# A change to a kernel

A Trainium2 kernel in Tile for eight cores. Each change is traced through the code before it is run; then its result is given, and at the end why.

## The inputs

From the reference program:

~~~python
D_MODEL = 2048
BATCH = 1
SEQ = 512
DEPTH = 1
ATTN_HEADS = 8
ATTN_QK_DIM = 64
ATTN_V_DIM = 2 * ATTN_QK_DIM
ATTN_QK_WIDTH = ATTN_HEADS * 2 * ATTN_QK_DIM
ATTN_WIDTH = ATTN_HEADS * ATTN_V_DIM
Q_BLOCK = 128
MLSTM_HEADS = 4
MLSTM_QK_DIM = 128
MLSTM_V_DIM = 256
MLSTM_QK_WIDTH = MLSTM_HEADS * MLSTM_QK_DIM
MLSTM_WIDTH = MLSTM_HEADS * MLSTM_V_DIM
CONV_WIDTH = 4
CHUNK = 64
N_MEM = 256
CROSS_HEADS = 4
CROSS_HEAD_DIM = 128
CROSS_WIDTH = CROSS_HEADS * CROSS_HEAD_DIM
D_FF = 4 * D_MODEL
EPS = 1e-6
IN_WIDTHS = (ATTN_QK_WIDTH, ATTN_QK_WIDTH, ATTN_WIDTH, 2 * MLSTM_QK_WIDTH, MLSTM_WIDTH, MLSTM_WIDTH, MLSTM_HEADS, MLSTM_HEADS, D_MODEL, D_MODEL)
IN_WIDTH = sum(IN_WIDTHS)
kernel_name = "hybrid_diffattn_mlstm_gated_block"
_drawn_inputs = setup_float32
def setup_float32(seed: int = 0) -> dict:
    key = jax.random.key(0)
    ks = iter(jax.random.split(key, 40))
    f32 = jnp.float32
    def normal(shape, scale):
        return jax.random.normal(next(ks), shape, f32) * scale
    def gain(shape):
        return 1.0 + normal(shape, 0.02)
    L = DEPTH
    return {
        "x": normal((BATCH, SEQ, D_MODEL), 1.0),
        "mem": normal((BATCH, N_MEM, D_MODEL), 1.0),
        "norm_mix": gain((L, D_MODEL)),
        "w_in": normal((L, D_MODEL, IN_WIDTH), D_MODEL ** -0.5),
        "b_igate": normal((L, MLSTM_HEADS), 0.1),
        "b_fgate": jnp.broadcast_to(jnp.linspace(3.0, 6.0, MLSTM_HEADS, dtype=f32), (L, MLSTM_HEADS)) + normal((L, MLSTM_HEADS), 0.1),
        "conv_w": normal((L, CONV_WIDTH, 2 * MLSTM_QK_WIDTH), CONV_WIDTH ** -0.5),
        "conv_b": normal((L, 2 * MLSTM_QK_WIDTH), 0.02),
        "lam_q1": normal((L, ATTN_QK_DIM), 0.1),
        "lam_k1": normal((L, ATTN_QK_DIM), 0.1),
        "lam_q2": normal((L, ATTN_QK_DIM), 0.1),
        "lam_k2": normal((L, ATTN_QK_DIM), 0.1),
        "attn_norm": gain((L, ATTN_V_DIM)),
        "mlstm_norm": gain((L, MLSTM_WIDTH)),
        "w_attn_br": normal((L, ATTN_WIDTH, D_MODEL), ATTN_WIDTH ** -0.5),
        "w_mlstm_br": normal((L, MLSTM_WIDTH, D_MODEL), MLSTM_WIDTH ** -0.5),
        "w_out": normal((L, D_MODEL, D_MODEL), D_MODEL ** -0.5),
        "norm_cross": gain((L, D_MODEL)),
        "norm_mem": gain((L, D_MODEL)),
        "w_cq": normal((L, D_MODEL, CROSS_WIDTH), D_MODEL ** -0.5),
        "w_ckv": normal((L, D_MODEL, 2 * CROSS_WIDTH), D_MODEL ** -0.5),
        "w_co": normal((L, CROSS_WIDTH, D_MODEL), CROSS_WIDTH ** -0.5),
        "norm_mlp": gain((L, D_MODEL)),
        "w_up": normal((L, D_MODEL, D_FF), D_MODEL ** -0.5),
        "w_down": normal((L, D_FF, D_MODEL), D_FF ** -0.5),
        "norm_final": gain((D_MODEL,)),
    }
def setup_float32(seed=0):
    import zlib
    import numpy as np
    out = dict(_drawn_inputs(seed))
    spreads = {}
    factors = {'norm_mix': 3.127,
     'b_igate': 64.0,
     'conv_b': 8.0,
     'lam_k1': 8.0,
     'lam_q2': 8.0,
     'attn_norm': 7.312,
     'mlstm_norm': 8.0,
     'norm_cross': 8.0,
     'norm_mem': 8.0,
     'norm_mlp': 9.848,
     'norm_final': 7.45}
    for name, (base, spread) in spreads.items():
        noise = np.random.default_rng([zlib.crc32(name.encode()), seed]).standard_normal(out[name].shape)
        drawn = base * np.exp(spread * noise) if base else spread * noise
        out[name] = __import__('jax').numpy.asarray(drawn.astype(out[name].dtype))
    for name, factor in factors.items():
        out[name] = (out[name] * factor).astype(out[name].dtype)
    return out
def setup_inputs():
    return {k: jnp.asarray(v).astype(jnp.bfloat16) for k, v in setup_float32(0).items()}
~~~

## The kernel

This version passes the check below. Parts that the changes do not touch are left out, as marked.

~~~python
from contextlib import ExitStack, contextmanager
import numpy as np
import concourse.bass as bass
import concourse.tile as tile
from concourse import mybir
F = mybir.ActivationFunctionType
A = mybir.AluOpType
AX = mybir.AxisListType
BF = mybir.dt.bfloat16
FH = mybir.dt.float16
F32 = mybir.dt.float32
D, S, NK = 2048, 512, 16
EPS = 1e-6
ALL8 = ("core_a", "core_b", "hbm")
G8 = [list(range(8))]
NEG = -1.0e30
O_AQ, O_AK, O_AV, O_MQK, O_MV, O_MO, O_MI, O_MF, O_GA, O_GM = 0, 1024, 2048, 3072, 4096, 5120, 6144, 6148, 6152, 8200
def input_shard_spec():
    return {
        "conv_w": (None, None, ALL8),
        "conv_b": (None, ALL8),
        "mlstm_norm": (None, ALL8),
        "b_igate": (None, ("core_a", "core_b")),
        "b_fgate": (None, ("core_a", "core_b")),
        "w_attn_br": (None, None, ALL8),
        "w_mlstm_br": (None, None, ALL8),
        "w_out": (None, None, ALL8),
        "w_ckv": (None, None, ALL8),
        "w_co": (None, None, ALL8),
        "w_up": (None, None, ALL8),
        "w_down": (None, None, ALL8),
        "w_cq": (None, ALL8, None),
        "norm_cross": (None, ALL8),
        "norm_mlp": (None, ALL8),
        "norm_final": (ALL8,),
    }
def _tables():
    p = np.arange(128)[:, None]
    c = np.arange(512)[None, :]
    dist = (p + 384 - c).astype(np.float64)
    nb = np.zeros((8, 128, 512), np.float32)
    for h in range(8):
        nb[h] = np.where(dist >= 0, dist * 2.0 ** -(h + 1), -NEG)
    s = np.arange(128)[:, None]
    j = np.arange(128)[None, :]
    mm = np.where(s <= j, 0.0, -NEG).astype(np.float32)
    return nb, mm
def kernel(tc, ins, outs):
    nc = tc.nc
    V, T, SC, P, SY = nc.vector, nc.tensor, nc.scalar, nc.gpsimd, nc.sync
    out = outs[0]
    nbt, mmt = _tables()
    nb_d = nc.inline_tensor(nbt, name="negbias_tab")
    mm_d = nc.inline_tensor(mmt, name="mmask_tab")
    id_d = nc.inline_tensor(np.eye(128, dtype=np.float32), name="ident_tab")
    pid = SY.partition_id()
    vpid = V.partition_id()
    TB = [("xr", 16384, 0, 26), ("wmqk", 4096, 0, 26), ("wv1", 4352, 0, 35), ("waq", 4096, 0, 37), ("wak", 4096, 0, 43), ("wv2", 8192, 0, 58),
          *[(f"fs{i}", 2080, 0, 57) for i in range(4)], ("xT", 16384, 0, 95), ("Rx", 2048, 0, 96), ("negb", 2048, 0, 55),
          ("mmask", 512, 0, 49), ("onesf", 512, 0, 45), ("tri", 512, 0, 40), ("lamv", 512, 0, 40), ("lt", 512, 0, 40), *[(f"cd4{i}", 256, 0, 33) for i in range(4)],
          ("u", 1056, 0, 33), ("mqk", 1024, 0, 39), ("qkA", 8192, 0, 51), ("va", 1024, 0, 62), ("vm1", 1056, 0, 53), ("tho", 1024, 0, 60),
          ("Mx", 2048, 30, 50), *[(f"Md{i}", 512, 30, 50) for i in range(2)], *[(f"pt{i}", 1024, 30, 53) for i in range(4)],
          *[(f"ee{i}", 2048, 30, 52) for i in range(4)], *[(f"pe{i}", 1024, 30, 59) for i in range(4)],
          *[(f"wT{i}", 1024, 30, 62) for i in range(4)], *[(f"dd{i}", 256, 30, 59) for i in range(4)], *[(f"jm{i}", 512, 30, 55) for i in range(2)],
          ("hg", 1024, 40, 65), ("hf", 1024, 40, 61), ("hmT", 1024, 40, 69), ("sqa", 1024, 40, 64), ("attT", 1024, 40, 72), ("attf", 2048, 40, 68),
          ("qT", 1024, 0, 54), ("kT", 1024, 0, 54), ("attA", 8192, 0, 98), ("hmA", 8192, 0, 102),
          ("wga", 8192, 0, 84), ("wgm", 8192, 0, 95), *[(f"tg{i}", 512, 58, 102) for i in range(8)], *[(f"zg{i}", 1024, 58, 96) for i in range(2)],
          ("wab", 4096, 28, 98), ("wmb", 4096, 28, 102), ("wout", 8192, 28, 109), ("wcq", 2048, 28, 111), ("xo", 2048, 28, 80),
          ("memb", 16384, 28, 78), ("wckv", 4096, 28, 78), ("jmm", 2048, 50, 65), ("Rm", 1024, 60, 79), ("ck", 512, 70, 82),
          ("ckA", 4096, 68, 115), ("cv", 2048, 78, 118), ("yA00", 4096, 68, 88), ("yA01", 4096, 68, 91), ("yA10", 4096, 68, 107), ("yA11", 4096, 68, 110),
          ("s1A0", 1024, 68, 95), ("s1A1", 1024, 104, 114), ("cqA0", 2048, 68, 98), ("cqA1", 2048, 104, 116), ("coA0", 2048, 68, 114), ("coA1", 2048, 104, 128),
          *[(f"ya{h}", 2048, 70, 103) for h in range(2)], *[(f"ym{h}{j}", 1024, 70, 103) for h in range(2) for j in range(2)],
          *[(f"yb{h}{j}", 512, 70, 106) for h in range(2) for j in range(2)], ("x1", 4096, 85, 175),
          *[(f"{n}{h}", b, 85, 120) for n, b in (("x1b", 1024), ("sq1", 1024), ("cqS", 2048), ("s1s", 1024), ("s1t", 128), ("cqT", 256), ("cp", 512), ("cpT", 512), ("co", 256), ("cd", 256)) for h in range(2)],
          ("sq2", 2048, 95, 130), *[(f"x2b{h}{j}", 512, 95, 140) for h in range(2) for j in range(2)],
          *[(f"x2A0{j}", 4096, 68, 135) for j in range(2)], *[(f"x2A1{j}", 4096, 104, 160) for j in range(2)],
          ("wup0", 16384, 62, 150), ("wup1", 16384, 66, 160), ("wdn0", 8192, 82, 300), ("wdn1", 8192, 90, 300), ("wdn2", 8192, 100, 300), ("wdn3", 8192, 105, 300),
          *[(f"uA{h}{q}", 8192, (104, 128)[h], 300) for h in range(2) for q in range(4)], *[(f"fA{t}", 4128, 161, 300) for t in range(4)],
          *[(f"rl{i}", 1024, 100, 160) for i in range(2)], *[(f"ub{i}", 1024, 100, 163) for i in range(4)], ("x2t", 4096, 150, 300),
          *[(f"x3{i}", 1024, 161, 300) for i in range(2)], *[(f"pk{i}", 544, 161, 300) for i in range(2)], *[(f"j3{i}", 1024, 161, 300) for i in range(2)],
          *[(f"ob{i}", 4096, 165, 300) for i in range(2)]]
    OFF, placed = {}, []
    for nm, b, t0, t1 in sorted(TB, key=lambda e: (e[1] < 2000, -e[3], -e[1])):
        o = 0
        while True:
            hit = [q for q in placed if q[2] < t1 and t0 < q[3] and q[0] < o + b and o < q[1]]
            if not hit:
                break
            o = max(q[1] for q in hit)
        o = (o + 31) // 32 * 32
        placed.append((o, o + b, t0, t1))
        OFF[nm] = (o, b)
    PLAN_END = max(q[1] for q in placed)
    with ExitStack() as es:
        tpid = T.partition_id()
        cst = es.enter_context(tc.sbuf_pool(name="cst", bufs=1))
        big = es.enter_context(tc.sbuf_pool(name="big", bufs=1))
        pp = es.enter_context(tc.psum_pool(name="pp", bufs=1))
        PB = {"acc": 2, "sp": 2, "ml": 2, "wt": 1, "po": 1}
        cnt = {}
        def pt_(tag, shape=(128, 512), dt=F32):
            return pp.tile(list(shape), dt, name=tag, tag=tag, bufs=PB[tag])
        def acc(shape=(128, 512), dt=F32):
            return pt_("acc", shape, dt)
        def ct(shape, dt=F32, name="c"):
            return cst.tile(list(shape), dt, name=name)
        def sb(name, shape, dt, slot=None):
            return big.tile(list(shape), dt, name=name, offset=OFF[slot or name][0])
        def rot(pre, n, shape, dt):
            i = cnt.get(pre, 0)
            cnt[pre] = i + 1
            return sb(f"{pre}{i % n}", shape, dt)
        def fs():
            return rot("fs", 4, [128, 520], F32)
        def ld(t, src):
            return SY.dma_start(out=t, in_=src)
        w_in = ins["w_in"]
        def wslice(off, width):
            return w_in[0, :, bass.ds(pid * width + off, width)].rearrange("(k p) n -> p k n", p=128)
        def ldk(t, src, n):
            st = t.shape[1] // n
            for q in range(n):
                ld(t[:, q * st:(q + 1) * st, :], src[:, q * st:(q + 1) * st, :])
        xr = sb("xr", [128, 4, D], BF)
        xv = ins["x"][0].rearrange("(t p) f -> p t f", p=128)
        identf = ct([128, 128], F32, "identf")
        g4 = ct([32, 128], BF, "g4")
        ld(identf[:], id_d[:, :])
        SC.dma_start(out=xr[:, :, 0:512], in_=xv[:, :, 0:512])
        for i, nm in enumerate(("norm_mix", "norm_mem")):
            ld(g4[16 * i:16 * i + 16, :], ins[nm][0].rearrange("(k p) -> k p", p=128))
        SC.dma_start(out=xr[:, :, 512:1024], in_=xv[:, :, 512:1024])
        ld(xr[:, :, 1024:1536], xv[:, :, 1024:1536])
        SC.dma_start(out=xr[:, :, 1536:2048], in_=xv[:, :, 1536:2048])
        wmqk = sb("wmqk", [128, NK, 128], BF)
        wv1 = sb("wv1", [128, NK, 136], BF)
        waq = sb("waq", [128, NK, 128], BF)
        wak = sb("wak", [128, NK, 128], BF)
        wv2 = sb("wv2", [128, NK, 256], BF)
        negb = sb("negb", [128, 512], F32)
        cw = ct([128, 4], BF, "cw")
        colsb = ct([128, 4], BF, "colsb")
        gate_b = ct([128, 2], BF, "gate_b")
        lamv = sb("lamv", [128, 4, 64], BF)
        mmask = sb("mmask", [128, 128], F32)
        gmlp_b = ct([128, 4], BF, "gmlp_b")
        gfin = ct([128, 256], BF, "gfin")
        smalls = [(cw[:], ins["conv_w"][0].rearrange("j c -> c j")),
                  (colsb[:, 0:1], ins["conv_b"][0].rearrange("(c o) -> c o", o=1)),
                  (gate_b[:, 0:1], ins["b_igate"][0].partition_broadcast(128)),
                  (gate_b[:, 1:2], ins["b_fgate"][0].partition_broadcast(128)),
                  (mmask[:], mm_d[:, :]),
                  (colsb[:, 1:2], ins["mlstm_norm"][0].rearrange("(c o) -> c o", o=1)),
                  (colsb[:, 2:3], ins["attn_norm"][0].rearrange("(c o) -> c o", o=1)),
                  *[(lamv[:, i, :], ins[nm][0].partition_broadcast(128)) for i, nm in enumerate(("lam_q1", "lam_k1", "lam_q2", "lam_k2"))],
                  (gmlp_b[:, 0:2], ins["norm_mlp"][0].rearrange("(j p) -> p j", p=128)),
                  (gmlp_b[:, 2:4], ins["norm_cross"][0].rearrange("(j p) -> p j", p=128)),
                  (gfin[:], ins["norm_final"][0:256].partition_broadcast(128))]
        def ldi(t, src):
            ld(t, src)
            if smalls:
                ld(*smalls.pop(0))
        for t, off, w0, w1 in ((wmqk, O_MQK, 0, 128), (wv1, O_MV, 0, 128), (wv1, O_MI, 128, 136), (waq, O_AQ, 0, 128), (wak, O_AK, 0, 128)):
            if w0:
                ld(t[:, :, w0:w1], w_in[0, :, off:off + 8].rearrange("(k p) n -> p k n", p=128))
                continue
            for q in range(2):
                ldi(t[:, 8 * q:8 * q + 8, w0:w1], wslice(off, 128)[:, 8 * q:8 * q + 8])
        ld(negb[:], nb_d[bass.ds(pid, 1), :, :].rearrange("o p f -> (o p) f"))
        for q in range(4):
            for c0, off in ((0, O_AV), (128, O_MO)):
                ldi(wv2[:, 4 * q:4 * q + 4, c0:c0 + 128], wslice(off, 128)[:, 4 * q:4 * q + 4])
        wga = sb("wga", [128, NK, 256], BF)
        ldk(wga, wslice(O_GA, 256), 8)
        wgm = sb("wgm", [128, NK, 256], BF)
        ldk(wgm, wslice(O_GM, 256), 8)
        xo = sb("xo", [128, 4, 256], BF)
        ld(xo[:], ins["x"][0, :, bass.ds(pid * 256, 256)].rearrange("(t p) f -> p t f", p=128))
        mbuf = sb("memb", [128, 4, D], BF)
        memr = mbuf[:, 0:2, :]
        memT = mbuf[:, 2:4, :].bitcast(FH).rearrange("p a (b c) -> p (a b) c", c=256)
        mv_ = ins["mem"][0].rearrange("(t p) f -> p t f", p=128)
        for q in range(4):
            ld(memr[:, :, 512 * q:512 * q + 512], mv_[:, :, 512 * q:512 * q + 512])
        wckv = sb("wckv", [128, NK, 128], BF)
        ldk(wckv, ins["w_ckv"][0].rearrange("(k p) n -> p k n", p=128), 4)
        wab = sb("wab", [128, 8, 256], BF)
        ldk(wab, ins["w_attn_br"][0].rearrange("(k p) n -> p k n", p=128), 2)
        wmb = sb("wmb", [128, 8, 256], BF)
        ldk(wmb, ins["w_mlstm_br"][0].rearrange("(k p) n -> p k n", p=128), 2)
        wout = sb("wout", [128, NK, 256], BF)
        ldk(wout, ins["w_out"][0].rearrange("(k p) n -> p k n", p=128), 8)
        wcq = sb("wcq", [128, 2, 512], BF)
        ld(wcq[:], ins["w_cq"][0].rearrange("(k p) n -> p k n", p=128))
        wco = ct([128, 4, 256], BF, "wco")
        ld(wco[:], ins["w_co"][0].rearrange("(k p) n -> p k n", p=128))
        identb = ct([128, 128], BF, "identb")
        V.tensor_copy(identb[:], identf[:])
        identh = ct([128, 128], FH, "identh")
        V.tensor_copy(identh[:], identf[:])
        onesb = ct([128, 128], BF, "onesb")
        V.memset(onesb[:], 1.0)
        onesf = sb("onesf", [128, 128], F32)
        V.memset(onesf[:], 1.0)
        mhalf = ct([128, 8], F32, "mhalf")
        V.memset(mhalf[:], -0.5)
        ET = mybir.EngineType
        start_es = ExitStack()
        start_es.enter_context(tc.manual_schedule(engines={ET.DVE, ET.Activation}))
        def rsq(ss, n, inv, name):
            m = ct([128, n], F32, name + "_m")
            V.tensor_scalar(out=m[:], in0=ss, scalar1=inv, scalar2=EPS, op0=A.mult, op1=A.add)
            r = ct([128, n], F32, name)
            P.tensor_tensor(out=r[:], in0=m[:], in1=mhalf[:, 0:n], op=A.pow)
            return r
        def rsq_g(ss, n, inv, name):
            m = ct([128, n], F32, name + "_m")
            yield DV(n)
            V.tensor_scalar(out=m[:], in0=ss, scalar1=inv, scalar2=EPS, op0=A.mult, op1=A.add)
            r = ct([128, n], F32, name)
            yield PW
            P.tensor_tensor(out=r[:], in0=m[:], in1=mhalf[:, 0:n], op=A.pow)
            return r
# ... lines 224 to 226 left out
        V.tensor_copy(gT[:], gp[:])
        xT = sb("xT", [128, NK, 512], FH)
        ss16 = ct([128, 4, 4], F32, "ss16")
        rots = ["acc", "sp", "ml"]
        warm = ct([128, 1], F32, "warm")
        SC.activation(out=warm[:], in_=mhalf[:, 0:1], func=F.Copy)
        def squares(q):
            for t in range(4):
                src = xr[:, t, q * 512:(q + 1) * 512]
                o = ss16[:, t, q:q + 1]
                j = fs()[:].bitcast(BF)[:, 0:512]
                if t == 0 or (t == 1 and q):
                    SC.activation(out=j, in_=src, func=F.Square, accum_out=o)
                else:
                    V.scalar_tensor_tensor(out=j, in0=src, scalar=1.0, in1=src, op0=A.mult, op1=A.mult, accum_out=o)
        for q in range(4):
            for k in range(4 * q, 4 * q + 4):
# ... lines 244 to 246 left out
                if k % 2 == 0:
                    V.tensor_scalar_mul(out=xT[:, k, :], in0=tp[:], scalar1=gT[:, k:k + 1])
                else:
                    SC.activation(out=xT[:, k, :], in_=tp[:], func=F.Copy, scale=gT[:, k:k + 1])
            if q:
                squares(q - 1)
# ... lines 253 to 258 left out
        def bcast_cols(cols, n, tag):
            pb = pt_(tag, (128, 128 * n))
            for t in range(n):
                T.matmul(pb[:, t * 128:(t + 1) * 128], lhsT=cols[:, t:t + 1].to_broadcast([128, 128]), rhs=identf[:], start=True, stop=True)
            return pb
        Rx = sb("Rx", [128, 512], F32)
        pb = bcast_cols(rx, 4, "wt")
        V.tensor_copy(Rx[:], pb[:])
        cols = ct([128, 4], F32, "cols")
        cwf = ct([128, 4], F32, "cwf")
# ... lines 269 to 281 left out
        class Plan:
            def __init__(self, clock):
                self.free = dict(clock)
                self.ev, self.slots, self.th, self.end, self.lag = {}, {}, [], 0.0, 0.0
            def add(self, prio, gen, ready=0.0):
                t = {"g": gen, "r": ready, "p": prio, "q": None}
                self._next(t)
                self.th.append(t)
            def _next(self, t):
                t["q"] = next(t["g"], None)
            def fork(self, prio, gen):
                self.add(prio, gen, self.end + self.lag)
            def sig(self, key, delay=0.0):
                self.ev[key] = self.end + self.lag + delay
            def rel(self, tag):
                self.slots[tag].append(self.end + self.lag)
            def run_until(self, keys):
                while not keys or not all(k in self.ev for k in keys):
# ... lines 300 to 304 left out
                    c = []
                    for n, t in enumerate(self.th):
                        kind, what = t["q"][:2]
                        if kind == "E":
# ... lines 309 to 331 left out
        S_ = Plan({"PE": 22.0, "DVE": 27.0, "ACT": 25.0, "POOL": 22.0, "DMA": 0.0})
        S_.slots = {"acc": [0.0] * 2, "sp": [0.0] * 2, "ml": [0.0] * 2, "wt": [0.0], "po": [0.0], "pd": [0.0] * 4, "ya": [0.0]}
        S_.ev = {"rx": 27.0, "Rx": 29.0, "x": 22.0}
        sig, rel = S_.sig, S_.rel
        def W(key):
            return ("W", key)
        def Q(tag):
            return ("A", tag)
        def PE(c):
            return ("E", "PE", c)
        def mm(n, cnt=1):
            return PE(cnt * max(0.03, n * 0.000513))
        def DV(n, k=0.00104):
            return ("E", "DVE", 0.07 + n * k)
        def AC(n):
            return ("E", "ACT", 0.1 + n * 0.0009)
        PO, PW = ("E", "POOL", 0.1), ("E", "POOL", 1.0)
        def xsig(key, mb, q=0.35):
            at = max(S_.free["DMA"], S_.end + 0.4)
            S_.free["DMA"] = at + 2.91 * mb
            S_.ev[key] = at + 2.91 * mb + q
        AG = "R p f -> S p R f"
# ... lines 354 to 356 left out
        def exchange(dests):
            with tc.collective(replica_groups=G8, shared_outs=[d[:] for d in dests], sems=len(dests)) as cc:
                for d, s in zip(dests, cc.sems):
                    sem_of[id(d)] = s
                def send(dst, src, pat=AG, kind="repeat"):
                    sm = sem_of[id(dst)]
                    inc = cc.remote_dma_broadcast_einops(dst[:], src, remote_sem=sm, **{kind: pat})
                    cc.wait_inc(sm, inc, acquire=[dst[:]])
                yield send
        def gemm_g(ps, wt, c0, n0=0, n=512):
            for k0 in range(0, NK, 4):
                yield mm(n, 4)
                for k in range(k0, k0 + 4):
                    T.matmul(ps[:], lhsT=wt[:, k, c0:c0 + 128], rhs=xT[:, k, n0:n0 + n], start=(k == 0), stop=(k == NK - 1))
        def gemm_t(ps, wt, t, n):
            for k0 in range(0, NK, 4):
                yield mm(n, 4)
                for k in range(k0, k0 + 4):
                    T.matmul(ps[:], lhsT=xT[:, k, t * 128:(t + 1) * 128], rhs=wt[:, k, :], start=(k == 0), stop=(k == NK - 1))
        def bcast_g(cols, n, pb):
            yield PE(0.27 * n)
            for t in range(n):
                T.matmul(pb[:, t * 128:(t + 1) * 128], lhsT=cols[:, t:t + 1].to_broadcast([128, 128]), rhs=identf[:], start=True, stop=True)
        qkA = sb("qkA", [128, 8, 512], FH)
        attA = sb("attA", [128, 8, 512], FH)
        hmA = sb("hmA", [128, 8, 512], FH)
        ssA = ct([128, 8, 4], F32, "ssA")
        vm1 = sb("vm1", [128, 4, 129], FH)
        gz = ct([128, 4, 8], F32, "gz")
        va = sb("va", [128, 4, 128], FH)
        tho = sb("tho", [128, 4, 128], FH)
        qT = sb("qT", [128, 512], FH)
        kT = sb("kT", [128, 512], FH)
        Mx = sb("Mx", [128, 512], F32)
        acol = ct([128, 4], F32, "acol")
# ... lines 392 to 438 left out
        def conv_g():
# ... lines 440 to 443 left out
            sig("mqk_gemm")
            yield W("Rx")
            yield W("par")
            u = sb("u", [128, 528], FH)
            yield DV(512)
            V.memset(u[:, 0:3], 0.0)
            V.tensor_mul(u[:, 3:515], ps[:], Rx[:])
            rel("acc")
            yield Q("ml")
            pcv = pt_("ml")
            yield mm(512, 4)
            for j in range(4):
                T.matmul(pcv[:], lhsT=cds[j][:], rhs=u[:, j:j + 512], start=(j == 0), stop=(j == 3))
            th = fs()[:].bitcast(FH)[:, 0:512]
            yield AC(512)
            SC.activation(out=th, in_=pcv[:], func=F.Tanh, scale=0.5, bias=hcb[:])
# ... lines 460 to 522 left out
        def v1e_g(t, pv):
            yield W("rx")
            yield DV(60)
            V.tensor_scalar_mul(out=gz[:, t, :], in0=pv[:, 128:136], scalar1=rx[:, t:t + 1])
            sig(f"gz{t}")
            yield AC(160)
            if t == 0:
                P.memset(vm1[:, :, 128:129], 1.0)
            SC.activation(out=vm1[:, t, 0:128], in_=pv[:, 0:128], func=F.Copy, scale=rx[:, t:t + 1])
            rel("sp")
            if t == 3:
                sig("vm1")
# ... lines 535 to 598 left out
        def hm_g():
# ... lines 600 to 622 left out
            yield PO
            snd[0](hmA, hmT[:])
            xsig("hm", 1)
        def aqk_g():
            yield W("mqk_gemm")
            for wt, dst, key in ((waq, qT, "q"), (wak, kT, "k")):
                yield W(f"a{key}go")
                yield Q("acc")
                ps = acc()
                yield from gemm_g(ps, wt, 0)
                S_.fork(0.5, aqke_g(ps, key))
        def aqke_g(ps, key):
            yield W("Rx")
            yield DV(512)
            if key == "q":
                V.scalar_tensor_tensor(out=qT[:], in0=ps[:], scalar=-0.125, in1=Rx[:], op0=A.mult, op1=A.mult)
            else:
                V.tensor_mul(kT[:], ps[:], Rx[:])
            rel("acc")
            sig(key)
        def v2_g():
            yield W("v2go")
            for t in range(4):
                tag = ("acc", "po")[t % 2]
                yield Q(tag)
                pv = pt_(tag, (128, 256))
                yield from gemm_t(pv, wv2, t, 256)
                S_.fork(0.5, v2e_g(t, pv, tag))
                if t == 2:
                    sig("g0go")
        def v2e_g(t, pv, tag):
            yield AC(160)
            SC.activation(out=va[:, t, :], in_=pv[:, 0:128], func=F.Copy, scale=rx[:, t:t + 1])
            yield AC(160)
            SC.activation(out=tho[:, t, :], in_=pv[:, 128:256], func=F.Tanh, scale=rxh[:, t:t + 1])
            rel(tag)
            sig(f"va{t}")
            sig(f"tho{t}")
        aw = {}
        def attS_g(i, m):
# ... lines 663 to 668 left out
                yield PE(n * 0.00075)
                T.matmul(sp[:, 0:n], lhsT=qT[64 * m:64 * m + 64, 128 * i:128 * i + 128], rhs=kT[64 * m:64 * m + 64, 0:n], start=True, stop=True)
                sbt = fs()
                mn = cst.tile([128, 1], F32, name="mn", tag="mn", bufs=4)
                yield DV(n)
                V.tensor_tensor_reduce(out=sbt[:, 0:n], in0=sp[:, 0:n], in1=negb[:, 512 - n:512], scale=1.0, scalar=3.0e38, op0=A.add, op1=A.min, accum_out=mn[:])
                rel("sp")
                pe = rot("pe", 4, [128, 512], FH)
                l = cst.tile([128, 1], F32, name="l", tag="l", bufs=4)
                yield AC(n + 180)
                SC.activation(out=pe[:, 0:n], in_=sbt[:, 0:n], func=F.Exp, scale=-1.0, bias=mn[:], accum_out=l[:])
                ri = cst.tile([128, 1], F32, name="ri", tag="ri", bufs=4)
# ... lines 681 to 691 left out
        def attW_g():
            wTs = {}
            for i in (3, 2, 1, 0):
                n = 128 * (i + 1)
                yield W(f"aw{i}0")
                yield W(f"aw{i}1")
                yield Q("wt")
                wtp = pt_("wt")
                yield mm(128, 2 * i + 2)
                for b in range(i + 1):
                    for m in range(2):
                        T.matmul(wtp[:, b * 128:(b + 1) * 128], lhsT=aw[i, m][0][:, b * 128:(b + 1) * 128], rhs=aw[i, m][1][:], start=(m == 0), stop=(m == 1))
                rel("pd")
                rel("pd")
                wTs[i] = sb(f"wT{i}", [128, 512], FH)
                yield AC(n)
                SC.activation(out=wTs[i][:, 0:n], in_=wtp[:, 0:n], func=F.Copy)
                rel("wt")
            for b in range(4):
                yield W(f"va{b}")
            yield Q("po")
            po = pt_("po")
            yield mm(128, 10)
            for i in range(4):
                for b in range(i + 1):
                    T.matmul(po[:, 128 * i:128 * i + 128], lhsT=va[:, b, :], rhs=wTs[i][:, b * 128:(b + 1) * 128], start=(b == 0), stop=(b == i))
            yield AC(512)
            SC.activation(out=sqa[:], in_=po[:], func=F.Square)
            S_.fork(1, attf_g(po))
            yield Q("sp")
            pss = pt_("sp", (128, 4))
            yield PE(0.1)
            for t in range(4):
                T.matmul(pss[:, t:t + 1], lhsT=sqa[:, 128 * t:128 * t + 128], rhs=onesb[:, 0:1], start=True, stop=True)
            ra = yield from rsq_g(pss[:], 4, 1.0 / 128, "ra")
            rel("sp")
            yield Q("sp")
            pb = pt_("sp")
            yield from bcast_g(ra, 4, pb)
            attT = sb("attT", [128, 512], FH)
            yield W("attf")
            yield DV(560)
            V.scalar_tensor_tensor(out=attT[:], in0=pb[:], scalar=gat[:], in1=attf[:], op0=A.mult, op1=A.mult)
            rel("sp")
            yield PO
            snd[0](attA, attT[:])
            xsig("att", 1)
        def attf_g(po):
            yield DV(512)
            V.tensor_copy(attf[:], po[:])
            rel("po")
            sig("attf")
        mss = ct([128, 2, 2], F32, "mss")
        def memsq_g():
            yield W("memgo")
            for t in range(2):
                for q in range(2):
                    jmm = sb("jmm", [128, 1024], BF)
                    yield AC(1000)
                    SC.activation(out=jmm[:], in_=memr[:, t, 1024 * q:1024 * q + 1024], func=F.Square, accum_out=mss[:, t, q:q + 1])
            ms2 = ct([128, 2], F32, "ms2")
            yield DV(10)
            V.tensor_reduce(out=ms2[:], in_=mss[:], axis=AX.X, op=A.add)
            rmem = yield from rsq_g(ms2[:], 2, 1.0 / D, "rmem")
            yield Q("wt")
            pbm = pt_("wt", (128, 256))
            yield from bcast_g(rmem, 2, pbm)
            Rm = sb("Rm", [128, 256], F32)
            yield DV(256)
            V.tensor_copy(Rm[:], pbm[:])
            rel("wt")
            for k in range(NK):
                yield W(f"mt{k}")
            yield W("ckvgo")
            yield Q("po")
            pc = pt_("po", (128, 256))
            for k0 in range(0, NK, 4):
                yield mm(256, 4)
                for k in range(k0, k0 + 4):
                    T.matmul(pc[:], lhsT=wckv[:, k, :], rhs=memT[:, k, :], start=(k == 0), stop=(k == NK - 1))
            ck = sb("ck", [128, 256], FH)
            yield DV(256)
            V.tensor_mul(ck[:], pc[:], Rm[:])
            rel("po")
            yield W("Cb")
            yield PO
            snd[1](ckA, ck[:])
            xsig("ck", 0.5)
        def memT_g(par):
            yield W("memgo")
            for k in range(par, NK, 2):
                yield Q("ml")
                tp = pt_("ml", (128, 256), BF)
                yield mm(128, 2)
                for t in range(2):
                    T.transpose(tp[:, t * 128:(t + 1) * 128], memr[:, t, k * 128:(k + 1) * 128], identb[:])
                if par:
                    yield DV(190)
                    V.tensor_scalar_mul(out=memT[:, k, :], in0=tp[:], scalar1=gT[:, 16 + k:17 + k])
                else:
                    yield AC(280)
                    SC.activation(out=memT[:, k, :], in_=tp[:], func=F.Copy, scale=gT[:, 16 + k:17 + k])
                rel("ml")
                sig(f"mt{k}")
        wcqh = wcq[:].bitcast(FH)
        def xo_g():
            yield W("xogo")
            for j in range(2):
                yield Q("ml")
                tp = pt_("ml", (128, 512), BF)
                yield mm(128, 4)
                for t in range(4):
                    T.transpose(tp[:, t * 128:(t + 1) * 128], xo[:, t, j * 128:(j + 1) * 128], identb[:])
                yield DV(256)
                V.tensor_copy(xoT[:, j, :], tp[:])
                rel("ml")
            yield W("wcqgo")
            yield W("gmlp")
            for k in range(2):
                yield DV(190)
                V.tensor_scalar_mul(out=wcqh[:, k, :], in0=wcq[:, k, :], scalar1=gmlp[:, 2 + k:3 + k])
            sig("xo")
        cv = [None]
        def cv_g():
            yield W("ck")
            cv[0] = sb("cv", [128, 2, 4, 128], FH)
            for mt in range(2):
                yield Q("ml")
                tp = pt_("ml", (128, 512), FH)
                yield mm(128, 4)
                for g in range(4):
                    T.transpose(tp[:, g * 128:(g + 1) * 128], ckA[:, 4 + g, mt * 128:(mt + 1) * 128], identh[:])
                yield AC(420)
                SC.activation(out=cv[0][:, mt].rearrange("p a b -> p (a b)"), in_=tp[:], func=F.Copy)
                rel("ml")
            sig("cv")
        def gates_g(h):
            yield W(f"g{h}go")
            for gi, wt in enumerate((wga, wgm)):
                for j in range(2):
                    yield Q("acc")
                    ps = acc((128, 256))
                    yield from gemm_g(ps, wt, 128 * j, 256 * h, 256)
                    S_.fork(4, gatee_g(ps, h, gi, j))
            for n in range(4):
                yield W(f"g{h}{n}")
            sig(f"g{h}")
        def gatee_g(ps, h, gi, j):
            zg = rot("zg", 2, [128, 256], F32)
            yield DV(256)
            V.tensor_mul(zg[:], ps[:], Rx[:, 256 * h:256 * h + 256])
            rel("acc")
            tg = sb(f"tg{4 * h + 2 * gi + j}", [128, 256], FH)
            yield AC(256)
            SC.activation(out=tg[:], in_=zg[:], func=F.Tanh, scale=0.5)
            tgs[h, gi, j] = tg
            sig(f"g{h}{2 * gi + j}")
        def y_g(h):
            yield W("hm")
            yield W("Cb")
            hs = slice(256 * h, 256 * h + 256)
            ya = sb(f"ya{h}", [128, 2, 256], F32)
            for wt, src, gi in ((wmb, hmA, 1), (wab, attA, 0)):
                if not gi:
                    yield W("att")
                for j in range(2):
                    yield Q("sp")
                    ps = pt_("sp", (128, 256))
                    for k0 in (0, 4):
                        yield mm(256, 4)
                        for k in range(k0, k0 + 4):
                            T.matmul(ps[:], lhsT=wt[:, k, 128 * j:128 * j + 128], rhs=src[:, k, hs], start=(k == 0), stop=(k == 7))
                    S_.fork(2, ye_g(h, j, gi, ps, ya))
        def ye_g(h, j, gi, ps, ya):
            yield W(f"g{h}{2 * gi + j}")
            if gi:
                yield DV(256)
                V.scalar_tensor_tensor(out=ya[:, j, :], in0=tgs[h, 1, j][:], scalar=1.0, in1=ps[:], op0=A.add, op1=A.mult)
                rel("sp")
            else:
                ym = sb(f"ym{h}{j}", [128, 256], F32)
                yield DV(256)
                V.scalar_tensor_tensor(out=ym[:], in0=tgs[h, 0, j][:], scalar=1.0, in1=ps[:], op0=A.add, op1=A.mult)
                rel("sp")
                yb = sb(f"yb{h}{j}", [128, 256], FH)
                yield DV(256)
                V.tensor_add(yb[:], ym[:], ya[:, j, :])
                yield PO
                snd[1](yA[h, j], yb[:])
                xsig(f"y{h}{j}", 0.5)
        def wout_g(h):
            hs = slice(256 * h, 256 * h + 256)
            yield W(f"y{h}0")
            yield W("xo")
            yield Q("acc")
            yield Q("acc")
            po = [acc((128, 256)), acc((128, 256))]
            for jj in range(2):
                yield W(f"y{h}{jj}")
                for j in range(2):
                    for k0 in (0, 4):
                        yield mm(256, 4)
                        for k in range(k0, k0 + 4):
                            T.matmul(po[j][:], lhsT=wout[:, 2 * k + jj, 128 * j:128 * j + 128], rhs=yA[h, jj][:, k, :], start=(jj == 0 and k == 0), stop=(jj == 1 and k == 7))
            x1b = sb(f"x1b{h}", [128, 2, 256], FH)
            sq1 = sb(f"sq1{h}", [128, 2, 256], BF)
            for j in range(2):
                yield DV(256)
                V.scalar_tensor_tensor(out=x1b[:, j, :], in0=po[j][:], scalar=0.5, in1=xoT[:, j, hs], op0=A.mult, op1=A.add)
            sig(f"x1b{h}")
            aw[h, "x1b"] = x1b
            S_.fork(6, x1_g(h, po))
            for j in range(2):
                yield AC(256)
                SC.activation(out=sq1[:, j, :], in_=x1b[:, j, :], func=F.Square)
            yield Q("ml")
            pss = pt_("ml", (128, 256))
            yield mm(256, 2)
            for j in range(2):
                T.matmul(pss[:], lhsT=onesb[:], rhs=sq1[:, j, :], start=(j == 0), stop=(j == 1))
            s1s = sb(f"s1s{h}", [128, 8, 32], F32)
            yield AC(256)
            SC.activation(out=s1s[:].rearrange("p a b -> p (a b)"), in_=pss[:], func=F.Copy)
            rel("ml")
            if h:
                yield W("Cc")
            yield PO
            snd[1 + h](s1A[h], s1s[:], A2A, "rearrange")
            xsig(f"s1{h}", 0.13)
        def x1_g(h, po):
            hs = slice(256 * h, 256 * h + 256)
            for j in range(2):
                yield DV(256)
                V.scalar_tensor_tensor(out=x1[:, j, hs], in0=po[j][:], scalar=0.5, in1=xoT[:, j, hs], op0=A.mult, op1=A.add)
                rel("acc")
            sig(f"x1{h}")
        def cq_g(h):
            yield W(f"x1b{h}")
            x1b = aw[h, "x1b"]
            cqS = sb(f"cqS{h}", [128, 8, 4, 32], FH)
            for g in range(2):
                yield Q("sp")
                pqs = pt_("sp", (128, 2, 256))
                yield mm(256, 4)
                for a in range(2):
                    for j in range(2):
                        T.matmul(pqs[:, a, :], lhsT=wcqh[:, j, 128 * (2 * g + a):128 * (2 * g + a) + 128], rhs=x1b[:, j, :], start=(j == 0), stop=(j == 1))
                S_.fork(1, cqe0_g(h, cqS, pqs, g))
                S_.fork(1, cqe1_g(h, cqS, pqs, g))
            for g in range(2):
                yield W(f"cqa{h}{g}")
                yield W(f"cqb{h}{g}")
                rel("sp")
            if h:
                yield W("Cc")
            yield PO
            snd[1 + h](cqA[h], cqS[:].rearrange("p s h t -> p s (h t)"), A2A, "rearrange")
            xsig(f"cq{h}", 0.25)
        def cqe0_g(h, cqS, pqs, g):
            yield AC(256)
            SC.activation(out=cqS[:, :, 2 * g, :], in_=pqs[:, 0, :].rearrange("p (s t) -> p s t", s=8), func=F.Copy)
            sig(f"cqa{h}{g}")
        def cqe1_g(h, cqS, pqs, g):
            yield DV(256)
            V.tensor_copy(cqS[:, :, 2 * g + 1, :], pqs[:, 1, :].rearrange("p (s t) -> p s t", s=8))
            sig(f"cqb{h}{g}")
        def rc_g(h):
            yield W(f"s1{h}")
            s1t = sb(f"s1t{h}", [128, 32], F32)
            yield DV(256)
            V.tensor_reduce(out=s1t[:], in_=s1A[h][:].rearrange("p r t -> p t r"), axis=AX.X, op=A.add)
            yield Q("sp")
            psr = pt_("sp", (128, 1))
            yield PE(0.1)
            for d in range(4):
                T.matmul(psr[32 * d:32 * d + 32, :], lhsT=s1t[0:1, :], rhs=identf[0:1, 0:1], start=True, stop=True, skip_group_check=True, tile_position=(0, 32 * d))
            rc = yield from rsq_g(psr[:], 1, 1.0 / D, f"rc{h}")
            rel("sp")
            psc = ct([128, 1], F32, f"psc{h}")
            yield DV(2)
            V.tensor_scalar_mul(out=psc[:], in0=rc[:], scalar1=128.0 ** -0.5)
            aw[h, "psc"] = psc
            sig(f"psc{h}")
        def cross_g(h):
            yield W(f"cq{h}")
            yield Q("ml")
            pq = pt_("ml", (128, 128))
            yield mm(128, 8)
            for r in range(8):
                T.matmul(pq[:], lhsT=identh[:], rhs=cqA[h][:, r, :], start=(r == 0), stop=(r == 7))
            cqT = sb(f"cqT{h}", [128, 128], FH)
            yield DV(128)
            V.tensor_copy(cqT[:], pq[:])
            rel("ml")
            yield W("ck")
            yield Q("wt")
            pcs = pt_("wt", (128, 256))
            yield PE(0.2)
            for g in range(4):
                T.matmul(pcs[32 * g:32 * g + 32, :], lhsT=cqT[:, 32 * g:32 * g + 32], rhs=ckA[:, g, :], start=True, stop=True, skip_group_check=True, tile_position=(0, 32 * g))
            cmx = ct([128, 1], F32, f"cmx{h}")
            cb = ct([128, 1], F32, f"cb{h}")
# ... lines 994 to 998 left out
            V.tensor_scalar_mul(out=cb[:], in0=cmx[:], scalar1=psc[:])
            cp = sb(f"cp{h}", [128, 256], FH)
            cl = ct([128, 1], F32, f"cl{h}")
            yield AC(440)
            SC.activation(out=cp[:], in_=pcs[:], func=F.Exp, scale=psc[:], bias=cb[:], accum_out=cl[:])
            rel("wt")
            cr = ct([128, 1], F32, f"cr{h}")
            cd = sb(f"cd{h}", [128, 128], FH)
            yield DV(200)
            V.reciprocal(cr[:], cl[:])
            V.tensor_scalar_mul(out=cd[:], in0=identh[:], scalar1=cr[:])
            yield Q("po")
            tp = pt_("po", (128, 2, 128))
            yield mm(128, 2)
            for mt in range(2):
                T.matmul(tp[:, mt, :], lhsT=cp[:, mt * 128:(mt + 1) * 128], rhs=cd[:], start=True, stop=True)
            cpT = sb(f"cpT{h}", [128, 2, 128], FH)
            yield DV(256)
            V.tensor_copy(cpT[:], tp[:])
            rel("po")
            yield W("cv")
# ... lines 1020 to 1022 left out
            for g in range(4):
                for mt in range(2):
                    T.matmul(pco[:, g, :], lhsT=cv[0][:, mt, g, :], rhs=cpT[:, mt, 32 * g:32 * g + 32], start=(mt == 0), stop=(mt == 1), skip_group_check=True)
            co = sb(f"co{h}", [128, 128], FH)
            yield DV(128)
            V.tensor_copy(co[:], pco[:].rearrange("p a b -> p (a b)"))
            rel("ml")
            yield PO
            snd[1 + h](coA[h], co[:])
            xsig(f"co{h}", 0.25)
        def wco_g(h):
            hs = slice(256 * h, 256 * h + 256)
            yield W(f"co{h}")
            yield W(f"x1{h}")
            for j in range(2):
# ... lines 1038 to 1077 left out
        def upe_g(ps, ub, h, j):
            rl_ = rot("rl", 2, [128, 256], F32)
            yield DV(256)
            V.tensor_relu(rl_[:], ps[:])
            rel("acc")
            yield AC(256)
            SC.activation(out=ub[:, j % 2, :], in_=rl_[:], func=F.Square)
            if j % 2:
                ubs[h, j // 2] = ub
                sig(f"u{h}{j // 2}")
        def usend_g():
            yield W("Cc")
            for h in range(2):
                for q in range(4):
                    yield W(f"u{h}{q}")
                    if h:
                        yield W("Cd")
                    yield PO
                    snd[2 + h](uA[h, q], ubs[h, q][:].rearrange("p a b -> p (a b)"))
                    xsig(f"uA{h}{q}", 1)
# ... lines 1098 to 1130 left out
        for key, at in (("par1", 20.0), ("par2", 26.0), ("par3", 36.0), ("v1go", 25.5), ("aqgo", 29.0), ("akgo", 32.0), ("v2go", 38.0), ("g1go", 45.5), ("xogo", 56.0), ("memgo", 56.0),
                        ("ckvgo", 52.5), ("wcqgo", 62.5), ("wabgo", 54.0), ("wmbgo", 55.6), ("woutgo", 61.6), ("y1go", 0.0)):
            S_.ev[key] = at
        with exchange([qkA, ssA, attA, hmA]) as send:
            snd[0] = send
            S_.add(0, par_g())
# ... lines 1137 to 1159 left out
        def wl_g(mk, st, src, n, c):
            t = mk()
            for q in range(n):
                yield ("E", "DMA", c)
                yield AC(1)
                at = SC.activation(out=gate[:], in_=mhalf[:, 0:1], func=F.Copy)
                d = ld(t[:, q * st:(q + 1) * st, :], src[:, q * st:(q + 1) * st, :])
                tc.add_manual_dep(d.ins, at.ins.name, dep, reason="paced load")
        def mk_w(lst, i, name, k, n):
            def mk():
                lst[i] = sb(name, [128, k, n], BF)
                return lst[i]
            return mk
        def wls_g():
            for q in range(2):
                yield from wl_g(mk_w(wup, q, f"wup{q}", NK, 512), 1, wuv[:, :, 512 * q:512 * q + 512], NK, 0.37)
                sig(f"wup{q}", 2.0)
            for q in range(4):
                yield W(("y10", "y11", "co0", "x200")[q])
                yield from wl_g(mk_w(wdn, q, f"wdn{q}", 16, 256), 4, wdv[:, 16 * q:16 * q + 16, :], 4, 0.78)
# ... lines 1180 to 1185 left out
        def cross_dests(h):
            s1A[h] = sb(f"s1A{h}", [128, 8, 32], F32)
            cqA[h] = sb(f"cqA{h}", [128, 8, 128], FH)
            coA[h] = sb(f"coA{h}", [128, 8, 128], FH)
            for j in range(2):
                x2A[h, j] = sb(f"x2A{h}{j}", [128, 8, 256], BF)
            return [s1A[h], cqA[h], coA[h], x2A[h, 0], x2A[h, 1]]
        def uA_dests(h):
            return [uA.setdefault((h, q), sb(f"uA{h}{q}", [128, 8, 512], BF)) for q in range(4)]
# ... lines 1195 to 1228 left out
        with exchange(fA) as send:
            for t in range(4):
                ps = pt_("wt" if t % 2 else "po", (128, 256))
                o = 128 * (t % 2)
                for j in range(8):
# ... lines 1234 to 1251 left out
~~~

## The check

Each version is built for the chip and then run in the instruction-level simulator with its race detector on. The run must end, and the outputs must be finite and agree with the reference within bounds. A version can fail by a data race, a semaphore race, a deadlock, NaN or inf, wrong values, a read of memory that it has not written, or a refusal by the build. The simulator fills memory that was never written with NaN and refuses most reads of bytes that still belong to an earlier tile. Tile gives a tile its slot at its first write; tiles of one tag take their slots in the order in which the code first writes them, while other ready work may be reordered; a deadlock over slots is found when the kernel is built.

## Change 1, to the kernel above

~~~diff
--- before.py
+++ after.py
@@ -56,22 +56,22 @@
     pid = SY.partition_id()
     vpid = V.partition_id()
     TB = [("xr", 16384, 0, 26), ("wmqk", 4096, 0, 26), ("wv1", 4352, 0, 35), ("waq", 4096, 0, 37), ("wak", 4096, 0, 43), ("wv2", 8192, 0, 58),
-          *[(f"fs{i}", 2080, 0, 57) for i in range(4)], ("xT", 16384, 0, 95), ("Rx", 2048, 0, 96), ("negb", 2048, 0, 55),
+          *[(f"fs{i}", 2080, 0, 57) for i in range(4)], ("xT", 16384, 0, 97), ("Rx", 2048, 0, 97), ("negb", 2048, 0, 55),
           ("mmask", 512, 0, 49), ("onesf", 512, 0, 45), ("tri", 512, 0, 40), ("lamv", 512, 0, 40), ("lt", 512, 0, 40), *[(f"cd4{i}", 256, 0, 33) for i in range(4)],
           ("u", 1056, 0, 33), ("mqk", 1024, 0, 39), ("qkA", 8192, 0, 51), ("va", 1024, 0, 62), ("vm1", 1056, 0, 53), ("tho", 1024, 0, 60),
           ("Mx", 2048, 30, 50), *[(f"Md{i}", 512, 30, 50) for i in range(2)], *[(f"pt{i}", 1024, 30, 53) for i in range(4)],
           *[(f"ee{i}", 2048, 30, 52) for i in range(4)], *[(f"pe{i}", 1024, 30, 59) for i in range(4)],
           *[(f"wT{i}", 1024, 30, 62) for i in range(4)], *[(f"dd{i}", 256, 30, 59) for i in range(4)], *[(f"jm{i}", 512, 30, 55) for i in range(2)],
           ("hg", 1024, 40, 65), ("hf", 1024, 40, 61), ("hmT", 1024, 40, 69), ("sqa", 1024, 40, 64), ("attT", 1024, 40, 72), ("attf", 2048, 40, 68),
-          ("qT", 1024, 0, 54), ("kT", 1024, 0, 54), ("attA", 8192, 0, 98), ("hmA", 8192, 0, 102),
-          ("wga", 8192, 0, 84), ("wgm", 8192, 0, 95), *[(f"tg{i}", 512, 58, 102) for i in range(8)], *[(f"zg{i}", 1024, 58, 96) for i in range(2)],
-          ("wab", 4096, 28, 98), ("wmb", 4096, 28, 102), ("wout", 8192, 28, 109), ("wcq", 2048, 28, 111), ("xo", 2048, 28, 80),
+          ("qT", 1024, 0, 54), ("kT", 1024, 0, 54), ("attA", 8192, 0, 104), ("hmA", 8192, 0, 104),
+          ("wga", 8192, 0, 97), ("wgm", 8192, 0, 97), *[(f"tg{i}", 512, 58, 105) for i in range(8)], *[(f"zg{i}", 1024, 58, 96) for i in range(2)],
+          ("wab", 4096, 28, 104), ("wmb", 4096, 28, 104), ("wout", 8192, 28, 109), ("wcq", 2048, 28, 111), ("xo", 2048, 28, 80),
           ("memb", 16384, 28, 78), ("wckv", 4096, 28, 78), ("jmm", 2048, 50, 65), ("Rm", 1024, 60, 79), ("ck", 512, 70, 82),
           ("ckA", 4096, 68, 115), ("cv", 2048, 78, 118), ("yA00", 4096, 68, 88), ("yA01", 4096, 68, 91), ("yA10", 4096, 68, 107), ("yA11", 4096, 68, 110),
           ("s1A0", 1024, 68, 95), ("s1A1", 1024, 104, 114), ("cqA0", 2048, 68, 98), ("cqA1", 2048, 104, 116), ("coA0", 2048, 68, 114), ("coA1", 2048, 104, 128),
           *[(f"ya{h}", 2048, 70, 103) for h in range(2)], *[(f"ym{h}{j}", 1024, 70, 103) for h in range(2) for j in range(2)],
           *[(f"yb{h}{j}", 512, 70, 106) for h in range(2) for j in range(2)], ("x1", 4096, 85, 175),
-          *[(f"{n}{h}", b, 85, 120) for n, b in (("x1b", 1024), ("sq1", 1024), ("cqS", 2048), ("s1s", 1024), ("s1t", 128), ("cqT", 256), ("cp", 512), ("cpT", 512), ("co", 256), ("cd", 256)) for h in range(2)],
+          *[(f"{n}{h}", b, (83, 104)[h], (100, 120)[h]) for n, b in (("x1b", 1024), ("sq1", 1024), ("cqS", 2048), ("s1s", 1024), ("s1t", 128), ("cqT", 256), ("cp", 512), ("cpT", 512), ("co", 256), ("cd", 256)) for h in range(2)],
           ("sq2", 2048, 95, 130), *[(f"x2b{h}{j}", 512, 95, 140) for h in range(2) for j in range(2)],
           *[(f"x2A0{j}", 4096, 68, 135) for j in range(2)], *[(f"x2A1{j}", 4096, 104, 160) for j in range(2)],
           ("wup0", 16384, 62, 150), ("wup1", 16384, 66, 160), ("wdn0", 8192, 82, 300), ("wdn1", 8192, 90, 300), ("wdn2", 8192, 100, 300), ("wdn3", 8192, 105, 300),
@@ -827,7 +827,7 @@
             sig("cv")
         def gates_g(h):
             yield W(f"g{h}go")
-            for gi, wt in enumerate((wga, wgm)):
+            for gi, wt in ((1, wgm), (0, wga)):
                 for j in range(2):
                     yield Q("acc")
                     ps = acc((128, 256))
@@ -849,6 +849,8 @@
         def y_g(h):
             yield W("hm")
             yield W("Cb")
+            if h:
+                yield W("g1")
             hs = slice(256 * h, 256 * h + 256)
             ya = sb(f"ya{h}", [128, 2, 256], F32)
             for wt, src, gi in ((wmb, hmA, 1), (wab, attA, 0)):
~~~

### Trace

1. The diff, hunk by hunk.
 - `TB`: later ends for `xT`, `Rx` (97), `attA`, `hmA`, `wab`, `wmb` (104), `wga`, `wgm` (97), `tg` (105). The ten small tiles per half change from (85,120) for both halves to (83,100) for half 0 and (104,120) for half 1. All are SBUF offsets computed by the placement loop; no shape changes.
 - `gates_g`: the order of `(0, wga), (1, wgm)` becomes `(1, wgm), (0, wga)`; this touches tag `acc`, rotation `zg`, slots `tg`, and plan events `g{h}{n}`.
 - `y_g`: half 1 additionally yields `W("g1")`, a plan event and not a hardware semaphore.

2. What the times mean. The placement tests `q[2] < t1 and t0 < q[3]`, so two tiles may share bytes only if one ends at or before the start of the other. The numbers issue no wait. Where its first write is on an engine that `manual_schedule` orders, and an access of the earlier tile would otherwise stand behind that write, by data or in the order that `manual_schedule` fixes, the later tile must therefore also come after that access in the emitted order; otherwise its write takes bytes that are still to be read. Extending an end or moving a start earlier removes sharing. New sharing can come from the half-0 end (120 to 100) and the half-1 start (85 to 104). Offsets of other tiles can move as well.

3. Space. Is the plan too full? In bytes at time 90: `xT`, `Rx` 18432; `attA`, `hmA`, `wga`, `wgm` 32768; `tg`, `zg` 6144; `wab`, `wmb`, `wout`, `wcq` 18432; `ckA`, `cv` 6144. Then `yA01`, `yA10`, `yA11` 12288; `s1A0`, `cqA0`, `coA0` 5120; `ya`, `ym`, `yb` 10240; `x1` 4096; half-0 smalls 7040; `x2A0` 8192; both `wup` 32768; `wdn0`, `wdn1` 16384. The total is 178048. The former plan at that time has no `wga` and has both small sets, which is 176896. At time 75 an unchanged set gives about 177152. The Trainium skill's SBUF page gives about 208 KiB usable, 212992 bytes, so about 34 KB remain for `cst` and gaps. The first-fit end itself cannot be formed without placing every entry, but the peak load rises by only about 1 KB.

4. Gate order. Does any index still assume `wga` first? `gatee_g` receives `gi` and writes `tg{4 * h + 2 * gi + j}`. For h=0 the trips are tg2, tg3, tg0, tg1; for h=1 they are tg6, tg7, tg4, tg5. It stores `tgs[h, gi, j]` and signals `g{h}{2 * gi + j}`. In `ye_g`, `gi` = 1 waits for `g{h}2` or `g{h}3` and reads `tgs[h, 1, j]`; the other branch reads `tgs[h, 0, j]`. `wgm` was loaded from `O_GM` and `wga` from `O_GA`, and branch 1 uses `wmb` with `hmA`. The pairing holds by name. Each gate has its own slot, so nothing is overwritten.

5. `zg` and `acc` under the new order. `zg` rotates over two slots, one per forked epilogue: four trips per half use two slots twice. Each epilogue writes `zg` with `V.tensor_mul`, calls `rel("acc")`, and then the tanh reads `zg`. A reuse is a new tile at the same offset, which Tile orders after the old tile's readers. The epilogues of one half have the same structure for both weights, so the swap alters operands only. Each gemm is still a group with `start=(k == 0)` over 16 matmuls in its own PSUM tile. Closed.

6. `W("g1")`. Can it wait for ever in the planner? `gates_g(1)` ends with `sig(f"g{h}")` after `g10` to `g13`, so the key exists. `gates_g(1)` itself waits for `g1go`, preset to 45.5, then for `acc` slots. `y_g` takes `sp` and only after the new wait, so the waiting generator holds no slot. `acc` is released by `gatee_g`, `x1_g`, `upe_g` and others; half 1 of the gates needs nothing that `y_g(1)` produces. The line that adds the generator is left out, and so is the selection in `run_until`. No cycle appears in the printed lines. The wait is at build time and adds no semaphore of its own.

7. Does the delay break the exchange? `y10` and `y11` go out through `snd[1]`, with `yA` as destinations. Their send simply moves later on every core alike; `wout_g(1)` waits for `y10`, then for `y11` before `jj` = 1. Ordering of the remote writes still goes through `cc.wait_inc`. Closed.

8. `xT`, `wga`, `wgm`, `Rx` now end at 97, but `zg` keeps 96 although its last read follows the last read of `Rx`. Does a tile start between? The starts in `TB` are 95 (`sq2`, `x2b`) and then 100 (`wdn2`, `rl`, `ub`). None lies from 96 to 99, so 96 and 97 permit the same sharing. For `wdn2`, the loop in `wls_g` waits in turn for `y10`, `y11`, `co0`; after `y11`, `g1` has been signalled and every gate access is emitted. `rl` and `ub` come with `up_g(0)`, partly left out; that boundary at 100 was already allowed with the former ends of 95 and 96.

9. `attA`, `hmA`, `wab`, `wmb` end at 104. Could half-1 smalls, starting at 104, overwrite them too early? `x1b1` is made in `wout_g(1)` after `W("y10")` and `W("y11")`. `y11` is signalled only after its `yb` send, whose epilogue follows the final group on `wab`, and the `wmb` groups precede it in the same generator. So all `y_g(1)` matmuls stand before `x1b1`. `y_g(0)` has no printed tie here, but `wout_g(0)` and its chain precede by a wide margin in the plan times. `ya` and `ym` end at 103 and their last read precedes the `yb` send. `tg` ends at 105, so the 104 tiles cannot share with it.

10. The new sharing: half-0 smalls end at 100. Which tiles can take their bytes? `wdn2` waits for `co0`, which `cross_g(0)` signals after sending the last small tile. That send is tracked, so the load waits for its source read. `wdn3` waits for `x200`, later still. `rl` and `ub` need the half-0 stream after the cross output. The 104 destinations belong to `cross_dests(1)` and `uA_dests(0)`, whose opening line is not printed.

11. The sharp case: `x1b1`, `sq1` and `cqS1` over `cp0`, `cd0`, `co0` or `cqA0`. Does a wait force `cross_g(0)` ahead of `wout_g(1)`? None is printed; the planner's clocks decide. The new `W("g1")` pushes half 1 later: 64 gate matmuls at about 0.131 us are about 8.4 us of PE time, then y, then the sends. Half 0 runs on without that wait. The direction is the safe one, and the declared ends (`cqA0` 98, smalls 100, `hmA` 104) agree with it. Not proved, since part of `run_until` is missing, but no printed line points to an inversion.

12. Weighing. The index changes, slots and exchange close by name; the plan wait has a producer that does not depend on its waiter. The riskiest new access is the first write of `x1b1` in bytes of a half-0 small tile; `W("y11")` behind `W("g1")` is the line that moves it past half 0. A lesser doubt is first-fit fragmentation. The forecast is that the check passes.

Verdict before the run: it passes the check (chance of passing: 73 in 100).

### Result

The version passed the check.

## Why change 1 passed

A near version deadlocked:

~~~text
concourse.bass_interp.DeadlockException: Deadlock detected!
Tile sq10_1300 (needed by I-1309, InstActivation from kernel.py::908) is waiting for a slot of tag 'offset=166016 bytes=1024 bufs=1 align_bytes=32' of pool 'big' (bufs=1); live tiles on the bytes of that tag's free slots: wga_164.
If tiles on the same bytes must be live at the same time, give one of them other bytes, for example with offset= or a larger ring window.
Core 0, ins I-1315, InstActivation from kernel.py::908 deadlocked waiting for instruction I-1309, InstActivation from kernel.py::908 to start in instruction I-1315
[cut]
~~~

From that version to this one (the hunks that bear on the fault; one other is left out):

~~~diff
--- before.py
+++ after.py
@@ -64,7 +64,7 @@
           *[(f"wT{i}", 1024, 30, 62) for i in range(4)], *[(f"dd{i}", 256, 30, 59) for i in range(4)], *[(f"jm{i}", 512, 30, 55) for i in range(2)],
           ("hg", 1024, 40, 65), ("hf", 1024, 40, 61), ("hmT", 1024, 40, 69), ("sqa", 1024, 40, 64), ("attT", 1024, 40, 72), ("attf", 2048, 40, 68),
-          ("qT", 1024, 0, 54), ("kT", 1024, 0, 54), ("attA", 8192, 0, 98), ("hmA", 8192, 0, 102),
-          ("wga", 8192, 0, 84), ("wgm", 8192, 0, 95), *[(f"tg{i}", 512, 58, 102) for i in range(8)], *[(f"zg{i}", 1024, 58, 96) for i in range(2)],
-          ("wab", 4096, 28, 98), ("wmb", 4096, 28, 102), ("wout", 8192, 28, 109), ("wcq", 2048, 28, 111), ("xo", 2048, 28, 80),
+          ("qT", 1024, 0, 54), ("kT", 1024, 0, 54), ("attA", 8192, 0, 104), ("hmA", 8192, 0, 104),
+          ("wga", 8192, 0, 97), ("wgm", 8192, 0, 97), *[(f"tg{i}", 512, 58, 105) for i in range(8)], *[(f"zg{i}", 1024, 58, 96) for i in range(2)],
+          ("wab", 4096, 28, 104), ("wmb", 4096, 28, 104), ("wout", 8192, 28, 109), ("wcq", 2048, 28, 111), ("xo", 2048, 28, 80),
           ("memb", 16384, 28, 78), ("wckv", 4096, 28, 78), ("jmm", 2048, 50, 65), ("Rm", 1024, 60, 79), ("ck", 512, 70, 82),
           ("ckA", 4096, 68, 115), ("cv", 2048, 78, 118), ("yA00", 4096, 68, 88), ("yA01", 4096, 68, 91), ("yA10", 4096, 68, 107), ("yA11", 4096, 68, 110),
@@ -72,5 +72,5 @@
           *[(f"ya{h}", 2048, 70, 103) for h in range(2)], *[(f"ym{h}{j}", 1024, 70, 103) for h in range(2) for j in range(2)],
           *[(f"yb{h}{j}", 512, 70, 106) for h in range(2) for j in range(2)], ("x1", 4096, 85, 175),
-          *[(f"{n}{h}", b, 85, 120) for n, b in (("x1b", 1024), ("sq1", 1024), ("cqS", 2048), ("s1s", 1024), ("s1t", 128), ("cqT", 256), ("cp", 512), ("cpT", 512), ("co", 256), ("cd", 256)) for h in range(2)],
+          *[(f"{n}{h}", b, (83, 104)[h], (100, 120)[h]) for n, b in (("x1b", 1024), ("sq1", 1024), ("cqS", 2048), ("s1s", 1024), ("s1t", 128), ("cqT", 256), ("cp", 512), ("cpT", 512), ("co", 256), ("cd", 256)) for h in range(2)],
           ("sq2", 2048, 95, 130), *[(f"x2b{h}{j}", 512, 95, 140) for h in range(2) for j in range(2)],
           *[(f"x2A0{j}", 4096, 68, 135) for j in range(2)], *[(f"x2A1{j}", 4096, 104, 160) for j in range(2)],
~~~

The weak place is the bytes that `wga` and the half-0 small tiles may share.

The gate swap makes `wga` the last weight that `gates_g(1)` reads: 32 `wgm` matmuls, then 32 on `wga`. `wout_g(0)`, which writes `sq10`, waits for `y00`, `y01` and `xo`, and for no gate of half 1. Its Square can therefore be emitted first.

The printed hunks do not touch `gates_g`, so the near version most likely had that order already; one hunk is left out. It kept `("wga", 8192, 0, 84)` and a start of 85 for `sq10`, as the removed lines show. The overlap test in the placement loop thus let both have the same bytes. The message names this pair: `sq10_1300` waits for offset 166016, where `wga_164` is live, and I-1315 waits for I-1309. How the cycle continues through `acc`, `zg` or the ACT queue is cut; likely the remaining gate work stands behind that Square.

Now `("wga", 8192, 0, 97)` overlaps `sq10` at 83 to 100, so the loop must place them apart. The earlier start of 83 is not needed for this pair.

In the kernel before, `enumerate((wga, wgm))` put the `wga` reads before the `wgm` reads, which the end of 84 matched.

The deciding rule, from code and message, is that tiles sharing bytes need the earlier one's last reader emitted ahead of the later one's first write, when that reader would otherwise stand behind the write, by data or in an order that `manual_schedule` fixes.

On a chip. No chip run of this version is shown, and a pass in the simulator leaves that open.

The trace in hindsight. The forecast was right, but no step decided it: the trace never asked whether `wga` and the half-0 small tiles share bytes. Step 8 looked only at starts from 95 to 100 and named former ends of 95 and 96, while `wga` formerly ended at 84 and the half-0 starts (85 before, 83 now) matter for it.

Step 2 is false in "its write takes bytes that are still to be read": the message shows the write waiting for the slot, a deadlock. Step 3 is off by 512 in "about 177152": the set at time 75 sums to 176640. It is also false in "the peak load rises by only about 1 KB": at times 70 and 71 `attT` adds 1024 to that set, so the old peak was 177664 and the new one, 178048, is 384 bytes higher. Step 12 is false in "moves it past half 0": `g1` and `y11` are signalled only by half-1 generators.

Steps 9 ("by a wide margin") and 11 guessed at planner times; 6, 8 and 10 met left-out lines. The pass settles the fragmentation doubt and the emission order for this build.

To carry over. When a change reorders the readers of a buffer whose bytes are shared by hand-set time windows, find its new last reader and check that every tile whose window starts at or after its declared end, and whose first write is on an engine that `manual_schedule` orders, is first written later in the emitted order.
